# A change to a kernel

A Trainium2 kernel in raw Bass. Each change is traced through the code before it is run; then its result is given, and at the end why.

## The inputs

From the reference program:

~~~python
D_MODEL = 1024
BATCH = 1
SEQ = 1024
DEPTH = 1
CHUNK = 64
LEFT_CHUNKS = 8
BAND = (LEFT_CHUNKS + 1) * CHUNK
ATT_HEADS = 8
ATT_HEAD_DIM = 64
ATT_WIDTH = ATT_HEADS * ATT_HEAD_DIM
MAX_REL_DIST = 128
SGU_CHUNK = 128
SGU_GROUPS = 4
SGU_WIDTH = 512
SGU_GROUP_DIM = SGU_WIDTH // SGU_GROUPS
N_BRANCHES = 2
IN_WIDTH = 3 * ATT_WIDTH + 2 * SGU_WIDTH + N_BRANCHES * D_MODEL
D_FF = -(-(8 * D_MODEL) // (3 * 256)) * 256
EPS = 1e-6
_first_inputs = first_inputs
_narrow_inputs = first_inputs
D_PLE = 256
M_HEADS = 4
M_HEAD_DIM = 128
M_WIDTH = M_HEADS * M_HEAD_DIM
M_CONV = 5
M_CHUNK = 64
N_GATE = 4 * M_HEADS
A_HEADS = 8
A_KV_HEADS = 2
A_HEAD_DIM = 64
A_WIDTH = A_HEADS * A_HEAD_DIM
A_KV_WIDTH = A_KV_HEADS * A_HEAD_DIM
A_GROUP = A_HEADS // A_KV_HEADS
WINDOW = 128
A_BLOCK = 128
MIX_WIDTH = M_WIDTH + A_WIDTH
IN_WIDTH_2 = 4 * M_WIDTH + N_GATE + A_WIDTH + 2 * A_KV_WIDTH
D_FF_2 = ((-(-8 * D_MODEL // 3) + 255) // 256) * 256
ALPHA = (2 * DEPTH) ** 0.25
KW = 16
def setup_inputs(seed=0):
    out = dict(first_inputs(seed))
    for name, value in second_inputs(seed + 1).items():
        if name != "x":
            out[name + "_2"] = value
    for name, value in third_inputs(seed + 2).items():
        if name != "x":
            out[name + "_3"] = value
    return out
def setup_inputs(seed=0):
    import zlib
    import numpy as np
    out = dict(_drawn_inputs(seed))
    spreads = {}
    factors = {'conv_b_2': 35.832}
    for name, (base, spread) in spreads.items():
        noise = np.random.default_rng([zlib.crc32(name.encode()), seed]).standard_normal(out[name].shape)
        drawn = base * np.exp(spread * noise) if base else spread * noise
        out[name] = __import__('jax').numpy.asarray(drawn.astype(out[name].dtype))
    for name, factor in factors.items():
        out[name] = (out[name] * factor).astype(out[name].dtype)
    return out
~~~

## The kernel

This version passes the check below. Parts that the changes do not touch are left out, as marked.

~~~python
from contextlib import ExitStack, contextmanager
import numpy as np
import concourse.bass as bass
from concourse import mybir
F32 = mybir.dt.float32
F32R = mybir.dt.float32r
ALU = mybir.AluOpType
ACT = mybir.ActivationFunctionType
P = 128
TOK = 1024
HALF = 512
D = 1024
KT = D // P
TT = TOK // P
EPS = 1e-6
ALPHA = 2.0 ** 0.25
NEG = -1e30
class Buffers:
    def __init__(self, q_t, k_t, v_tok, v_t, scores, probs, probs_t, total, bias):
        self.q_t, self.k_t, self.v_tok, self.v_t, self.scores = q_t, k_t, v_tok, v_t, scores
        self.probs, self.probs_t, self.total, self.bias = probs, probs_t, total, bias
class Turns:
    def __init__(self, engine):
        self.engine, self.base, self.per, self.reg, self.start = engine, {}, {}, None, {}
        self.turn = self.block = 0
    def count(self, name):
        n = self.base.get(name, 0)
        return n if self.reg is None or not self.per.get(name) else self.reg * self.per[name] + n
    def next(self, name):
        self.base[name] = self.base.get(name, 0) + 1
        return self.count(name)
    def some(self, name):
        return self.base.get(name, 0) > 0
    @contextmanager
    def loop(self, times, **per):
        first, turn, block = dict(self.base), self.turn, self.block
        with self.engine.Fori(0, times) as i:
            self.reg, self.per = i, per
            yield i
        self.reg, self.per = None, {}
        for name in {*self.base, *first}:
            grown = self.base.get(name, 0) - first.get(name, 0)
            assert grown == per.get(name, 0), (name, grown, per.get(name, 0))
            self.base[name] = first.get(name, 0) + grown * times
        assert (self.turn - turn) % 2 == 0 and (self.block - block) % 2 == 0
class Chain:
    def __init__(self, engine, sem):
        self.engine, self.sem, self.n, self.waited = engine, sem, 0, 0
    def link(self, instruction):
        instruction.then_inc(self.sem, 1)
        self.n += 1
        return instruction
    def sync(self):
        if self.n > self.waited:
            self.engine.wait_ge(self.sem, self.n)
            self.waited = self.n
    def reset(self):
        self.sync()
        if self.n:
            self.engine.sem_clear(self.sem)
        self.n = self.waited = 0
PARAMS = [("norm_mix", 8), ("b_gate", 16), ("norm_ffn", 8), ("norm_final", 8),
          ("heads", 52), ("gate_b", 1), ("sink", 8),
          ("ln1_g", 8), ("ln1_b", 8), ("ln2_g", 8), ("ln2_b", 8),
          ("ln3_g", 8), ("glu", 136), ("b_z", 4), ("cln_g", 4), ("cln_b", 4),
          ("pw_b", 4), ("gn_conv", 4), ("pairs", 20), ("final_g", 8),
          ("eps6", 1), ("eps5", 1)]
COL, N_PARAMS = {}, 0
for _name, _n in PARAMS:
    COL[_name] = N_PARAMS
    N_PARAMS += _n
RESERVED = 16512
M_HEADS = 4
TAPS = 5
HEAD_PAR = 2 * (TAPS + 1) + 1
FFN_TILES = 22
FFN_PAIRS = FFN_TILES // 2
ATT_BIAS_1 = 640
HEADS = 8
HEAD_PAIRS = HEADS // 2
SGU_TILES = 4
CONV_TILES = 4
CONV_TAPS = 31
REACH = CONV_TAPS // 2
GLU_PAR = CONV_TAPS + 3
PAIR_PAR = 5
def keys_1(p):
    first = max(0, p - 4)
    return first * P, (p + 1 - first) * P, ATT_BIAS_1 - (p + 1 - first) * P
def keys_2(p):
    first, last = max(0, p - 1), min(TT - 1, p + 1)
    return first * P, (last + 1 - first) * P, (first - p + 1) * P
BIAS_3 = [(0, 512, 0), (0, 512, 512)] + [((p - 2) * P, 576, 1024) for p in range(2, 6)] \
    + [(512, 512, 1600), (512, 512, 2112)]
N_BIAS_3 = 2624
def keys_3(p):
    return BIAS_3[p]
def mixer_program(nc, x_t, blocks, n_blocks, params, consts, bias_1, bias_2, bias_3, sgu_rows, sgu_w, p_t,
                  out_t):
    with ExitStack() as ctx:
        def at(name, kib, shape, dtype=F32):
            return nc.alloc_sbuf_tensor_at(name, shape, dtype, offset=RESERVED + int(kib * 1024))
        ctx.enter_context(nc.sbuf_tensor("arena", [P, 52 * 1024 - 256], F32))
        raw = at("raw", 0, [P, 2, 1024])
        w_hi = at("w_hi", 8, [P, 2, 8, P], F32R)
        w_lo = at("w_lo", 16, [P, 2, 8, P], F32R)
        x_hi = at("x_hi", 24, [P, KT, TOK], F32R)
        x_lo = at("x_lo", 56, [P, KT, TOK], F32R)
        h = at("h", 88, [P, KT, TOK])
        par = at("par", 200, [P, N_PARAMS])
# ... lines 111 to 119 left out
        def attention_buffers(base, kib, probs_kib, bias_kib, bias_width):
            return Buffers(
                q_t=at(base + "q_t", kib, [P, TOK]), k_t=at(base + "k_t", kib + 4, [P, TOK]),
                v_tok=at(base + "v_tok", kib + 8, [P, TT, P]), v_t=at(base + "v_t", kib + 12, [P, TOK]),
                scores=at(base + "scores", kib + 12, [P, 2, 640]),
                probs_t=at(base + "probs_t", kib + 17, [P, 2, 2, 5, P]),
                total=at(base + "att_sum", kib + 27, [P, TOK]), probs=at(base + "probs", probs_kib, [P, 2, 2, 640]),
                bias=at(base + "bias", bias_kib, [P, 2, bias_width]))
# ... lines 128 to 198 left out
        acc_all = ctx.enter_context(nc.psum_tensor("acc", [P, 4 * TOK], F32))
        acc = [acc_all[:, s * TOK:(s + 1) * TOK] for s in range(2)]
        turned = [acc_all[:, 2 * TOK + b * HALF:2 * TOK + (b + 1) * HALF] for b in range(3)]
        att_out = acc_all[:, 2 * TOK + 3 * HALF:4 * TOK]
        def sem(name):
            return ctx.enter_context(nc.semaphore(name))
        raw_in = [sem("raw_in0"), sem("raw_in1")]
        hi_split, w_split, w_used = sem("hi_split"), sem("w_split"), sem("w_used")
        acc_full = [sem("acc_full0"), sem("acc_full1")]
        acc_free = [sem("acc_free0"), sem("acc_free1")]
        x_in = [sem(f"x_in{k}") for k in range(KT)]
        const_in, x_back, bias_in, sgu_in = sem("const_in"), sem("x_back"), sem("bias_in"), sem("sgu_in")
        mask_in, p_in, group_in, stored = sem("mask_in"), sem("p_in"), sem("group_in"), sem("stored")
        rows_ready, hi_ready, lo_ready = sem("rows_ready"), sem("hi_ready"), sem("lo_ready")
# ... lines 213 to 225 left out
        def col(name, k=0):
            return par[:, COL[name] + k:COL[name] + k + 1]
        block = ctx.enter_context(nc.Block())
        def claim(e, t):
            s = t.turn % 2
            if t.some(f"acc{s}"):
                e.wait_ge(acc_free[s], t.count(f"acc{s}"))
            return s
        def await_acc(e, t):
            s = t.turn % 2
            e.wait_ge(acc_full[s], t.next(f"acc{s}"))
            t.turn += 1
            return s
        def pass_acc(t, turns=1):
            for _ in range(turns):
                t.next(f"acc{t.turn % 2}")
                t.turn += 1
        def await_all_taken(e, t):
            for s in range(2):
                e.wait_ge(acc_free[s], t.count(f"acc{s}"))
        def take_block(pe, t):
            pe.wait_ge(w_split, t.next("block"))
            t.block += 1
            return (t.block - 1) % 2
        def take_turn(pe, t):
            t.next(f"acc{t.turn % 2}")
            t.turn += 1
        def product(pe, t, pieces, fresh, parts_from=None):
            s = claim(pe, t)
            last = len(pieces) - 1
            for n, (slot, tile, hi, lo) in enumerate(pieces):
                if parts_from is not None:
                    pe.wait_ge(lo_ready, parts_from + n + 1)
                for m, (w, part) in enumerate(((w_hi, hi), (w_hi, lo), (w_lo, hi))):
                    for half in range(2):
                        c = slice(half * HALF, (half + 1) * HALF)
                        ins = pe.matmul(acc[s][:, c], w[:, slot, tile, :], part[:, c],
                                        start=(n == 0 and m == 0), stop=(n == last and m == 2))
                        if fresh and n == 0 and m == 0 and half == 0:
                            ins.then_inc(w_used, 1)
            ins.then_inc(acc_full[s], 1)
            t.next(f"acc{s}")
            t.turn += 1
        def feature_block(pe, t, parts_from=None):
            slot = take_block(pe, t)
            product(pe, t, [(slot, k, x_hi[:, k, :], x_lo[:, k, :]) for k in range(KT)], True, parts_from)
        def block_part(pe, t, slot, s, first, after):
            for k in range(first, after):
                for m, (w, part) in enumerate(((w_hi, x_hi), (w_hi, x_lo), (w_lo, x_hi))):
                    for half in range(2):
                        c = slice(half * HALF, (half + 1) * HALF)
                        ins = pe.matmul(acc[s][:, c], w[:, slot, k, :], part[:, k, c],
                                        start=(k == 0 and m == 0), stop=(k == KT - 1 and m == 2))
                        if k == 0 and m == 0 and half == 0:
                            ins.then_inc(w_used, 1)
            if after == KT:
                ins.then_inc(acc_full[s], 1)
        def skip_block(pe, t):
            slot, s = take_block(pe, t), claim(pe, t)
            pe.matmul(acc[s][:, 0:P], w_hi[:, slot, 0, :], x_hi[:, 0, 0:P], start=True, stop=True).then_inc(w_used, 1)
        def turn_tiles(pe, t, source):
            s = claim(pe, t)
            for i in range(TT):
                ins = pe.transpose(acc[s][:, i * P:(i + 1) * P], source[:, i * P:(i + 1) * P], ident[:, :])
            ins.then_inc(acc_full[s], 1)
            take_turn(pe, t)
        def row_block(pe, t, operands):
            n = len(operands)
            for _ in range(n):
                slot = take_block(pe, t)
                for j in range(KT // n):
                    product(pe, t, [(slot, j * n + k, hi, lo) for k, (hi, lo) in enumerate(operands)], j == 0)
        def sum_squares(pe, t, tiles=KT, weights=None):
            s = claim(pe, t)
            for k in range(tiles):
                pe.wait_ge(squared, t.next("squared"))
                for half in range(2):
                    c = slice(half * HALF, (half + 1) * HALF)
                    ins = pe.matmul(acc[s][:, c], mean_w[:, :], square[:, k % 2, c],
                                    start=(k == 0), stop=(k == tiles - 1))
                if k < tiles - 1:
                    ins.then_inc(square_used, 1)
            ins.then_inc(acc_full[s], 1)
            t.next(f"acc{s}")
            t.turn += 1
        def split_hi(act, t, source, hi):
            act.activation(hi, source, ACT.Copy).then_inc(hi_ready, 1)
            t.next("hi_ready")
        def split_lo(dve, t, source, hi, lo):
            dve.wait_ge(hi_ready, t.next("hi_ready"))
            dve.tensor_tensor(lo, source, hi.bitcast(F32), ALU.subtract).then_inc(lo_ready, 1)
            t.next("lo_ready")
        def mean_of_sum(pe, t):
            pe.wait_ge(sum_ready, t.next("sum_ready"))
            s = claim(pe, t)
            for half in range(2):
                c = slice(half * HALF, (half + 1) * HALF)
                ins = pe.matmul(acc[s][:, c], mean_w[:, :], rstd[:, c], start=True, stop=True)
            ins.then_inc(acc_full[s], 1)
            take_turn(pe, t)
        def norm_tensor(pe, t, centre=False):
            mean_of_sum(pe, t)
            if centre:
                sum_squares(pe, t)
            else:
                for _ in range(KT):
                    t.next("squared")
        def inverse_root(act, ch, out, source, eps, scale=1.0):
            ch.link(act.activation(out, source, ACT.Ln, bias=col(eps), scale=scale))
            ch.sync()
            return act.activation(out, out, ACT.Exp, scale=-0.5)
        def squares(act, t, k, source):
            if k >= 2:
                act.wait_ge(square_used, t.next("square_used"))
            act.activation(square[:, k % 2, :], source, ACT.Square).then_inc(squared, 1)
        def square_to_sum(act, t, k):
            if k == 2 or k >= 4:
                t.next("square_used")
            if k >= 2:
                act.wait_ge(square_used, t.count("square_used"))
            act.activation(square[:, k % 2, :], h[:, k, :], ACT.Square).then_inc(squared, 1)
            if k == KT - 1:
                t.next("square_used")
        def norm_scalar(act, t, ch, mode, centre=False, rows=False, eps="eps6", beta=None,
                        summed=False):
            if centre:
# ... lines 352 to 359 left out
            elif not summed:
                if not rows and t.some("acc0"):
                    await_all_taken(act, t)
                    act.wait_ge(hi_ready, t.count("hi_ready"))
                first = not rows and not t.some("acc0")
                for k in range(KT):
                    if first:
# ... lines 367 to 423 left out
        def sum_next_square(dve, t, j):
            dve.wait_ge(squared, t.next("squared"))
            if j == 0:
                return
            if j > 1:
                dve.wait_ge(square_used, t.count("square_used"))
            old = next_sum[:, :] if j > 1 else square[:, 0, :]
            if j == KT - 1:
                dve.tensor_tensor(rstd[:, :], old, square[:, j % 2, :], ALU.add).then_inc(sum_ready, 1)
            else:
                dve.tensor_tensor(next_sum[:, :], old, square[:, j % 2, :], ALU.add).then_inc(square_used, 1)
                t.next("square_used")
        def norm_vector(dve, t, ch, mode, gain, centre=False, rows=False, summed=False):
# ... lines 437 to 462 left out
            if mode == "hold":
                t.next("hi_ready")
                dve.wait_ge(hi_ready, t.next("hi_ready"))
        def expect_parts(t, n):
            before = t.base.get("lo_ready", 0)
            for _ in range(n):
                t.next("hi_ready")
                t.next("lo_ready")
            return before
        def await_parts(pe, t, n):
            for _ in range(n):
                t.next("hi_ready")
                t.next("lo_ready")
            pe.wait_ge(lo_ready, t.count("lo_ready"))
        def att_tensor(pe, t, a, keys, next_block=True, joint=False):
            ahead = 1 if joint else 0
            def rows_of(side):
                return slice(64 * side, 64 * side + 64)
            def score(p):
                first, count, _ = keys(p)
                if joint:
                    s = claim(pe, t)
                    take_turn(pe, t)
                    for side in range(2):
                        ins = pe.matmul(acc[s][:, side * HALF:side * HALF + count],
                                        a.q_t[rows_of(side), p * P:(p + 1) * P],
                                        a.k_t[rows_of(side), first:first + count], start=True, stop=True)
                    ins.then_inc(acc_full[s], 1)
                    return
                slots = []
# ... lines 493 to 495 left out
                for c0 in range(0, count, 512):
                    c1 = min(count, c0 + 512)
                    for side in range(2):
                        ins = pe.matmul(acc[slots[side]][:, c0:c1], a.q_t[rows_of(side), p * P:(p + 1) * P],
                                        a.k_t[rows_of(side), first + c0:first + c1], start=True, stop=True)
                        if c1 == count:
                            ins.then_inc(acc_full[slots[side]], 1)
            def turn_probs(p):
                count = keys(p)[1]
                def turn(bank, side, c, at):
                    w = min(P, count - c * P)
                    return pe.transpose(turned[bank][0:w, at * P:(at + 1) * P],
                                        a.probs[:, p % 2, side, ahead + c * P:ahead + c * P + w], ident[:, :])
# ... lines 509 to 550 left out
        def window_vector_steps(dve, t, ch, a, keys, n):
# ... lines 552 to 554 left out
            def take_scores(p):
                _, count, bias_at = keys(p)
                own, s = 8 * (p % 2), await_acc(dve, t)
                for side in range(2):
                    ins = dve.tensor_tensor_reduce(
                        out=window_scores[:, p % 2, side, 1:1 + count],
                        in0=acc[s][:, side * HALF:side * HALF + count],
                        in1=a.bias[:, side, bias_at:bias_at + count], scale=-1.0,
                        scalar=small[:, 40 + 2 * n + side:41 + 2 * n + side], op0=ALU.add, op1=ALU.min,
                        accum_out=small[:, own + side:own + side + 1])
                    ins.then_inc(acc_free[s] if side else first_scored, 1)
            def norm_probs(p):
                count, own = keys(p)[1], 8 * (p % 2)
                for side in range(2):
                    dve.wait_ge(exp_done, t.next("exp_done"))
                    ch.link(dve.reciprocal(small[:, own + 4 + side:own + 5 + side],
                                           small[:, own + 2 + side:own + 3 + side]))
                    ch.sync()
                    probs = a.probs[:, p % 2, side, 1:1 + count]
                    dve.tensor_scalar(probs, probs, small[:, own + 4 + side:own + 5 + side], None, ALU.mult)\
                       .then_inc(p_ready, 1)
            for p in range(TT + 1):
# ... lines 577 to 580 left out
        def att_vector(dve, t, ch, a, keys):
            def take_scores(p):
                _, count, bias_at = keys(p)
                slots = [await_acc(dve, t) for _ in range(2)]
                ch.link(dve.memset(small[:, 60:61], 3e38))
                ch.sync()
                for side, s in enumerate(slots):
                    dve.tensor_tensor_reduce(
                        out=a.scores[:, side, 0:count], in0=acc[s][:, 0:count],
                        in1=a.bias[:, side, bias_at:bias_at + count], scale=-1.0,
                        scalar=small[:, 60:61], op0=ALU.add, op1=ALU.min,
                        accum_out=small[:, side:side + 1]).then_inc(acc_free[s], 1)
            def norm_probs(p):
                count = keys(p)[1]
                for side in range(2):
                    dve.wait_ge(exp_done, t.next("exp_done"))
                    ch.link(dve.reciprocal(small[:, 4 + side:5 + side], small[:, 2 + side:3 + side]))
                    ch.sync()
                    probs = a.probs[:, p % 2, side, 0:count]
                    dve.tensor_scalar(probs, probs, small[:, 4 + side:5 + side], None, ALU.mult).then_inc(p_ready, 1)
            for p in range(TT + 1):
                if p >= 1:
                    norm_probs(p - 1)
                if p < TT:
                    take_scores(p)
        def att_scalar(act, t, ch, a, keys, joint=False, bias=None):
            def exponential(p, side):
                count = keys(p)[1]
# ... lines 609 to 626 left out
            def copy_turned(p):
                count = keys(p)[1]
                for side in range(2):
                    full = min(4, count // P)
                    act.wait_ge(turned_full, t.next("turned_full"))
                    act.activation(a.probs_t[:, p % 2, side, 0:full, :],
                                   turned[side][:, 0:full * P].rearrange("p (c q) -> p c q", q=P), ACT.Copy)\
                        .then_inc(turned_copied, 1)
                if count > HALF:
                    w = count - HALF
                    act.wait_ge(turned_full, t.next("turned_full"))
                    act.activation(a.probs_t[0:w, p % 2, :, 4, :],
                                   turned[2][0:w, 0:2 * P].rearrange("p (s q) -> p s q", q=P), ACT.Copy)\
                        .then_inc(turned_copied, 1)
            def take_outputs(half):
                act.wait_ge(pv_done, t.next("pv_done"))
                if half == 0 and t.some("lo_ready"):
                    act.wait_ge(lo_ready, t.count("lo_ready"))
                func, offset = (ACT.Copy, 0.0) if bias is None else (ACT.Identity, bias)
                ch.link(act.activation(a.total[:, half * HALF:(half + 1) * HALF], att_out, func, bias=offset))
            for n in range(TT + 2):
                if n < TT:
                    for side in range(2):
                        exponential(n, side)
                if n in (5, 9):
                    take_outputs(n // 9)
                if 1 <= n <= TT:
                    copy_turned(n - 1)
            ch.sync()
        def add_rows(dve, t, ch):
            for j in range(KT):
                s = await_acc(dve, t)
                dve.tensor_tensor(h[:, j, :], h[:, j, :], acc[s], ALU.add).then_inc(acc_free[s], 1)
        def projections_tensor(pe, t):
            feature_block(pe, t)
            turn_tiles(pe, t, band.v_t)
            feature_block(pe, t)
            await_all_taken(pe, t)
        def qkv_scalar(act, t, a):
            for dst, scale in ((a.v_t[:, :], 1.0), (a.q_t[:, :], 0.125),
                               (a.v_tok[:, :, :].rearrange("p a b -> p (a b)"), 1.0), (a.k_t[:, :], 1.0)):
                s = await_acc(act, t)
                act.activation(dst, acc[s], ACT.Copy, scale=scale).then_inc(acc_free[s], 1)
        def att1_tensor(pe, t):
            feature_block(pe, t, parts_from=expect_parts(t, KT))
            with t.loop(2, acc0=20, acc1=20, block=6, p_ready=32, turned_copied=40, hi_ready=2, lo_ready=2):
                for _ in range(2):
                    projections_tensor(pe, t)
                    att_tensor(pe, t, band, keys_1)
                    t.next("hi_ready")
                    t.next("lo_ready")
        def att1_scalar(act, t, ch):
            ch.reset()
            with t.loop(2, acc0=20, acc1=20, turned_full=40, pv_done=4, hi_ready=2, lo_ready=2) as i:
                for q in range(2):
                    act.dma_start(band.bias[:, :, :], bias_1[bass.ds(2 * i + q, 1)].rearrange("a p s k -> p (a s) k"))\
                        .then_inc(bias_in, 16)
                    qkv_scalar(act, t, band)
                    att_scalar(act, t, ch, band, keys_1)
                    split_hi(act, t, band.total[:, :],
                             att_hi[:, bass.ds(2 * i + q, 1), :].rearrange("p a n -> p (a n)"))
                    t.next("lo_ready")
                ch.reset()
        def att1_vector(dve, t, ch):
            ch.reset()
            with t.loop(2, acc0=20, acc1=20, exp_done=32, bias_in=2, hi_ready=2, lo_ready=2) as i:
                for q in range(2):
                    pass_acc(t, 4)
                    dve.wait_ge(bias_in, t.next("bias_in") * 16)
                    att_vector(dve, t, ch, band, keys_1)
                    where = bass.ds(2 * i + q, 1)
                    split_lo(dve, t, band.total[:, :], att_hi[:, where, :].rearrange("p a n -> p (a n)"),
                             att_lo[:, where, :].rearrange("p a n -> p (a n)"))
                ch.reset()
        def sgu_tensor(pe, t):
            for pair in range(2):
                if pair:
                    feature_block(pe, t)
                feature_block(pe, t)
                turn_tiles(pe, t, vs_t[:, 0, :])
                turn_tiles(pe, t, vs_t[:, 1, :])
            with t.loop(2, acc0=1, acc1=1, block=2):
                feature_block(pe, t)
                feature_block(pe, t)
            pe.wait_ge(sgu_w_ready, 1)
            pe.wait_ge(ln_ready, TT)
            for g in range(SGU_TILES):
                if g == 2:
                    feature_block(pe, t)
                s = claim(pe, t)
                for n in range(TT):
                    ins = pe.matmul(acc[s][:, n * P:(n + 1) * P], vs_tok[:, n, g * P:(g + 1) * P], sgu_wt[:, g, :],
                                    start=True, stop=True)
                ins.then_inc(acc_full[s], 1)
                t.next(f"acc{s}")
                t.turn += 1
            feature_block(pe, t)
            await_parts(pe, t, SGU_TILES)
        def gate_biases(act, ch, n):
            for branch in range(2):
                ch.link(act.activation(small[:, 56 + branch:57 + branch],
                                       par[:, bass.ds(n + COL["b_gate"] + 8 * branch, 1)], ACT.Copy))
            ch.reset()
        def take_gate(act, t, branch):
            s = await_acc(act, t)
            act.activation(gate[:, branch, :], acc[s], ACT.Sigmoid, bias=small[:, 56 + branch:57 + branch])\
               .then_inc(acc_free[s], 1)
# ... lines 734 to 799 left out
        def merge_gates_tensor(pe, t):
            feature_block(pe, t)
            feature_block(pe, t)
        def merge_branches_tensor(pe, t):
            slot = take_block(pe, t)
            product(pe, t, [(slot, k, att_hi[:, k, :], att_lo[:, k, :]) for k in range(4)], True)
            product(pe, t, [(slot, 4 + k, sgu_hi[:, k, :], sgu_lo[:, k, :]) for k in range(4)], False)
        def merge_rows_tensor(pe, t):
            await_parts(pe, t, 1)
            row_block(pe, t, [(part_hi[:, :], part_lo[:, :])])
        def merge_tensor(pe, t):
            merge_branches_tensor(pe, t)
            with t.loop(KT - 1, acc0=6, acc1=6, block=4, hi_ready=1, lo_ready=1):
                merge_gates_tensor(pe, t)
                merge_rows_tensor(pe, t)
                merge_branches_tensor(pe, t)
            merge_rows_tensor(pe, t)
        def merge_gates_scalar(act, t, ch, n):
            gate_biases(act, ch, n)
            act.wait_ge(lo_ready, t.count("lo_ready"))
            for branch in range(2):
                take_gate(act, t, branch)
        def merge_branches_scalar(act, t):
            pass_acc(t, 2)
            act.wait_ge(rows_ready, t.next("rows_ready"))
            split_hi(act, t, gate[:, 0, :], part_hi[:, :])
            t.next("lo_ready")
        def merge_scalar(act, t, ch):
            merge_branches_scalar(act, t)
            ch.reset()
            with t.loop(KT - 1, acc0=6, acc1=6, rows_ready=1, hi_ready=1, lo_ready=1) as i:
                merge_gates_scalar(act, t, ch, i + 1)
                pass_acc(t, KT)
                merge_branches_scalar(act, t)
        def merge_branches_vector(dve, t, ch):
            for branch in range(2):
                s = await_acc(dve, t)
                dve.tensor_tensor(gate[:, branch, :], gate[:, branch, :], acc[s], ALU.mult).then_inc(acc_free[s], 1)
            for s in range(2):
                dve.wait_ge(acc_free[s], t.count(f"acc{s}"))
            dve.tensor_tensor(gate[:, 0, :], gate[:, 0, :], gate[:, 1, :], ALU.add).then_inc(rows_ready, 1)
            split_lo(dve, t, gate[:, 0, :], part_hi[:, :], part_lo[:, :])
        def merge_vector(dve, t, ch):
            merge_branches_vector(dve, t, ch)
            dve.wait_ge(x_back, 16)
            with t.loop(KT - 1, acc0=6, acc1=6, hi_ready=1, lo_ready=1):
                pass_acc(t, 2)
                add_rows(dve, t, ch)
                merge_branches_vector(dve, t, ch)
        def ffn_tensor(pe, t):
            before = expect_parts(t, KT)
            for j in range(4):
                feature_block(pe, t, parts_from=before if j == 0 else None)
            with t.loop(FFN_PAIRS - 1, acc0=6, acc1=6, block=6, hi_ready=2, lo_ready=2):
                feature_block(pe, t)
                await_parts(pe, t, 2)
                row_block(pe, t, [(hid_hi[:, k, :], hid_lo[:, k, :]) for k in range(2)])
                for _ in range(3):
                    feature_block(pe, t)
            await_parts(pe, t, 2)
            row_block(pe, t, [(hid_hi[:, k, :], hid_lo[:, k, :]) for k in range(2)])
        def hidden_scalar(act, t, rows):
            for k in range(2):
                s = await_acc(act, t)
                if t.some("lo_ready"):
                    act.wait_ge(lo_ready, t.count("lo_ready"))
                act.activation(act_g[:, :], acc[s], ACT.Silu).then_inc(acc_free[s], 1)
                if k == 0 and rows:
                    pass_acc(t, KT)
                s = t.turn % 2
                pass_acc(t)
                act.wait_ge(acc_free[s], t.count(f"acc{s}"))
                split_hi(act, t, hid[:, :], hid_hi[:, k, :])
                t.next("lo_ready")
        def ffn_scalar(act, t, ch):
            hidden_scalar(act, t, False)
            with t.loop(FFN_PAIRS - 1, acc0=6, acc1=6, hi_ready=2, lo_ready=2):
                hidden_scalar(act, t, True)
        def hidden_vector(dve, t, ch, rows):
            for k in range(2):
                g = t.turn % 2
                pass_acc(t)
                gates = t.count(f"acc{g}")
                if k == 0 and rows:
                    add_rows(dve, t, ch)
                dve.wait_ge(acc_free[g], gates)
                s = await_acc(dve, t)
                dve.wait_ge(lo_ready, t.count("lo_ready"))
                dve.tensor_tensor(hid[:, :], act_g[:, :], acc[s], ALU.mult).then_inc(acc_free[s], 1)
                dve.wait_ge(acc_free[s], t.count(f"acc{s}"))
                split_lo(dve, t, hid[:, :], hid_hi[:, k, :], hid_lo[:, k, :])
        def ffn_vector(dve, t, ch):
            hidden_vector(dve, t, ch, False)
            with t.loop(FFN_PAIRS - 1, acc0=6, acc1=6, hi_ready=2, lo_ready=2):
                hidden_vector(dve, t, ch, True)
        def gates_tensor(pe, t):
            feature_block(pe, t, parts_from=expect_parts(t, KT))
            feature_block(pe, t)
            feature_block(pe, t)
            pe.wait_ge(rows_done, 3)
            s = claim(pe, t)
            for half, rows in enumerate((c_rows, m_rows)):
                for n in range(TT):
                    ins = pe.transpose(acc[s][:, half * HALF + n * 64:half * HALF + (n + 1) * 64],
                                       rows[:, n * P:(n + 1) * P], ident[0:64, 0:64])
            ins.then_inc(acc_full[s], 1)
            t.next(f"acc{s}")
            t.turn += 1
            pe.wait_ge(rows_done, 4)
            s = claim(pe, t)
            pe.matmul(acc[s][:, 0:HALF], mean_w[0:64, :], g_diag[:, :, :].rearrange("p a b -> p (a b)"),
                      start=True, stop=True).then_inc(acc_full[s], 1)
            t.next(f"acc{s}")
            t.turn += 1
        def conv_inputs(act, t):
            for part in range(2):
                s = await_acc(act, t)
                act.activation(conv_in[:, part, 4:TOK + 4], acc[s], ACT.Copy).then_inc(acc_free[s], 1)
        def gates_scalar(act, t, ch):
            act.dma_start(masks[:, :, :], consts[:, 2 * P:4 * P].rearrange("p (a b) -> p a b", b=P)).then_inc(mask_in, 16)
# ... lines 920 to 927 left out
            s = await_acc(act, t)
            ch.link(act.activation(c_col[:, :, :].rearrange("p a b -> p (a b)"), acc[s][:, 0:HALF], ACT.Copy))
            act.activation(em_col[:, :, :, :].rearrange("p a b c -> p (a b c)"), acc[s][:, HALF:TOK], ACT.Exp)\
               .then_inc(acc_free[s], 1)
            s = await_acc(act, t)
            act.activation(g_all[:, :, :].rearrange("p a b -> p (a b)"), acc[s][:, 0:HALF], ACT.Copy,
                           scale=float(D)).then_inc(acc_free[s], 1)
            ch.sync()
        def gates_vector(dve, t, ch):
# ... lines 937 to 942 left out
            ch.sync()
            ch.link(dve.tensor_scalar(log_f[:, :], f_rows[:, :], -1.0, None, ALU.mult))
            ch.sync()
            dve.tensor_tensor(soft[:, :], f_rows[:, :], log_f[:, :], ALU.max).then_inc(rows_done, 1)
# ... lines 947 to 951 left out
            ch.sync()
            forward, backward = (slice(0, 32), slice(None)), (slice(32, 64), slice(None, None, -1))
            for at_ in (forward, backward):
                ch.link(dve.tensor_tensor_scan(m_rows[at_], log_f[at_], gate_rows[at_], 0.0, ALU.add, ALU.max))
# ... lines 956 to 959 left out
            dve.tensor_tensor(c_rows[:, :], gate_rows[0:64, :], b_rows[:, :], ALU.subtract).then_inc(rows_done, 1)
            dve.tensor_scalar(m_rows[:, :], m_rows[:, :], -1.0, None, ALU.mult).then_inc(rows_done, 1)
            for n in range(TT):
                for rows, end in ((slice(0, 32), n * P + P - 1), (slice(32, 64), n * P)):
                    ins = dve.tensor_scalar(g_diag[rows, n, :], ident[rows, 0:64], b_rows[rows, end:end + 1], None,
                                            ALU.mult)
                    if n == TT - 1 and end == n * P:
                        ins.then_inc(rows_done, 1)
                    else:
# ... lines 969 to 990 left out
        NUM = [acc_all[:, 2 * TOK:3 * TOK], acc_all[:, 3 * TOK:4 * TOK]]
        def head_tensor(pe, t, rows):
# ... lines 993 to 1009 left out
            for way in range(2):
                s = claim(pe, t)
                for half in range(2):
                    c = slice(half * HALF, (half + 1) * HALF)
                    ins = pe.matmul(acc[s][:, c], pick[:, way, :], r_rows[:, c], start=True, stop=True)
                ins.then_inc(acc_full[s], 1)
                t.next(f"acc{s}")
                t.turn += 1
            for _ in range(2):
                pe.wait_ge(conv_ready, t.next("conv_ready"))
            def score(i):
                s = claim(pe, t)
                for j in range(TT):
                    ins = pe.matmul(acc[s][:, j * P:(j + 1) * P], conv_out[:, 1, j * P:(j + 1) * P],
                                    conv_out[:, 0, i * P:(i + 1) * P], start=True, stop=True)
                ins.then_inc(acc_full[s], 1)
                t.next(f"acc{s}")
                t.turn += 1
# ... lines 1028 to 1051 left out
        def head_scalar(act, t, ch, rows):
            act.wait_ge(head_ready, t.next("head_ready"))
            if rows:
                conv_inputs(act, t)
            def conv_silu(part):
                act.wait_ge(conv_summed, t.next("conv_summed"))
                act.activation(conv_out[:, part, :], conv_out[:, part, :], ACT.Silu,
                               bias=head_par[:, TAPS + part * (TAPS + 1):TAPS + 1 + part * (TAPS + 1)])\
                   .then_inc(conv_ready, 1)
# ... lines 1061 to 1093 left out
        def head_vector(dve, t, ch, head, rows):
# ... lines 1095 to 1112 left out
            for part in range(2):
                if part and rows:
                    add_rows(dve, t, ch)
                if taken:
                    dve.wait_ge(*taken[part])
                for j in range(TAPS):
                    shifted = conv_in[:, part, 2 + j:2 + j + TOK]
# ... lines 1120 to 1134 left out
            def arguments(i):
                for way in range(2):
                    ins = dve.scalar_tensor_tensor(out=wts[:, i % 3, i + way, :], in0=r_all[:, way, i * P:(i + 1) * P],
                                                   scalar=a_head[:, way, i, i:i + 1], in1=masks[:, way, :],
                                                   op0=ALU.add, op1=ALU.add)
                    ch.link(ins) if way == 0 else ins.then_inc(args_ready, 1)
            def weights(i):
                dve.wait_ge(w_exp, t.next("w_exp"))
                s = await_acc(dve, t)
                for way in range(2):
                    j0, j1 = (0, i + 1) if way == 0 else (i, TT)
                    w = wts[:, i % 3, j0 + way:j1 + way, :].rearrange("p a b -> p (a b)")
                    ins = dve.scalar_tensor_tensor(out=w, in0=acc[s][:, j0 * P:j1 * P], scalar=float(P) ** -0.5, in1=w,
                                                   op0=ALU.mult, op1=ALU.mult)
                    ch.link(ins) if way == 0 else ins.then_inc(acc_free[s], 1)
# ... lines 1150 to 1190 left out
        def mlstm_tensor(pe, t):
            head_tensor(pe, t, False)
            with t.loop(M_HEADS - 1, acc0=11, acc1=11, block=6, hi_ready=1, lo_ready=1, pick_ready=1, conv_ready=2,
                        num=10, h_ready=1):
                head_tensor(pe, t, True)
        def mlstm_scalar(act, t, ch):
            head_scalar(act, t, ch, False)
            with t.loop(M_HEADS - 1, acc0=11, acc1=11, hi_ready=1, lo_ready=1, head_ready=1, conv_summed=2,
                        num=10, args_ready=8, cols_ready=1, soft_ready=1):
                head_scalar(act, t, ch, True)
        def mlstm_vector(dve, t, ch):
            head_vector(dve, t, ch, 0, False)
            ch.reset()
            with t.loop(M_HEADS - 1, acc0=11, acc1=11, hi_ready=1, lo_ready=1, head_ready=1, w_exp=8,
                        num=10, soft_ready=1) as i:
                head_vector(dve, t, ch, i + 1, True)
                ch.reset()
# ... lines 1208 to 1222 left out
        def take_total(act, t, ch, a, hi):
            split_hi(act, t, a.total[:, :], hi)
            t.next("lo_ready")
# ... lines 1226 to 1254 left out
        def ple_tensor(pe, t):
            await_parts(pe, t, 2)
            row_block(pe, t, [(p_hi[:, k, :], p_lo[:, k, :]) for k in range(2)])
            with t.loop(KT // 2, acc0=1, acc1=1, block=2):
                feature_block(pe, t)
                feature_block(pe, t)
# ... lines 1261 to 1271 left out
            def gates(first):
                for q in range(2):
                    if not first:
                        act.wait_ge(ple_used, t.next("ple_used"))
                    s = await_acc(act, t)
                    act.activation(ple_gate[:, q, :], acc[s], ACT.Sigmoid).then_inc(acc_free[s], 1)
# ... lines 1278 to 1300 left out
        def glu_tensor(pe, t):
            before = expect_parts(t, KT)
            with t.loop(CONV_TILES // 2, acc0=2, acc1=2, block=4):
                for j in range(4):
                    feature_block(pe, t, parts_from=before if j == 0 else None)
            with t.loop(CONV_TILES // 2, acc0=1, acc1=1, block=2):
                for _ in range(2):
                    feature_block(pe, t)
        def glu_scalar(act, t, ch):
            with t.loop(CONV_TILES // 2, acc0=2, acc1=2, head_ready=1):
                act.wait_ge(head_ready, t.next("head_ready"))
                for q in range(2):
                    act.wait_ge(acc_free[(t.turn + 1) % 2], t.count(f"acc{(t.turn + 1) % 2}"))
                    s = await_acc(act, t)
                    act.activation(sigmoid[:, q, :], acc[s], ACT.Sigmoid, bias=glu_par[:, q, GLU_PAR - 1:GLU_PAR])\
                       .then_inc(acc_free[s], 1)
                    pass_acc(t)
            for j in range(CONV_TILES):
                s = await_acc(act, t)
                act.activation(z_conv[j], acc[s], ACT.Silu, bias=col("b_z", j)).then_inc(acc_free[s], 1)
# ... lines 1321 to 1351 left out
        def conv_tensor(pe, t):
            pe.wait_ge(conv_done, 1)
            s = claim(pe, t)
            for k in range(CONV_TILES):
                for half in range(2):
                    c = slice(half * HALF, (half + 1) * HALF)
                    ins = pe.matmul(acc[s][:, c], mean_w[:, :], conv_sum[:, k, c], start=(k == 0), stop=(k == CONV_TILES - 1))
            ins.then_inc(acc_full[s], 1)
            take_turn(pe, t)
            sum_squares(pe, t, CONV_TILES)
# ... lines 1362 to 1370 left out
        def group_sums(pe, t, squares_of):
            pe.wait_ge(group_in, 16)
            pe.wait_ge(squared, t.next("squared"))
            s = claim(pe, t)
            for half in range(2):
                c = slice(half * HALF, (half + 1) * HALF)
                ins = pe.matmul(acc[s][:, c], group_w[:, :], squares_of[:, c], start=True, stop=True)
            ins.then_inc(acc_full[s], 1)
            take_turn(pe, t)
        def conv_scalar(act, t, ch):
# ... lines 1381 to 1398 left out
            def square_group(g):
                act.activation(square3[:, g % 3, :], y_conv[:, g, :], ACT.Square).then_inc(squared, 1)
# ... lines 1401 to 1418 left out
        def gate_group(dve, ch, t, y, root, gain, z):
            ch.link(dve.scalar_tensor_tensor(out=y, in0=y, scalar=gain, in1=root, op0=ALU.mult, op1=ALU.mult))
            ch.sync()
            dve.tensor_tensor(y, y, z, ALU.mult).then_inc(rows_ready, 1)
# ... lines 1423 to 1450 left out
        def near_projections(pe, t, first):
            feature_block(pe, t)
            if not first:
                group_sums(pe, t, near_square[:, :])
            turn_tiles(pe, t, local.v_t)
            feature_block(pe, t)
            feature_block(pe, t)
        def near_rows(pe, t):
            await_parts(pe, t, 1)
            row_block(pe, t, [(att2_hi[:, :], att2_lo[:, :])])
# ... lines 1461 to 1475 left out
            def take(dst, func, scale=1.0, bias=0.0):
                s = await_acc(act, t)
                act.activation(dst, acc[s], func, scale=scale, bias=bias).then_inc(acc_free[s], 1)
            def take_root():
                s = await_acc(act, t)
                inverse_root(act, ch, near_square[:, :], acc[s], "eps6").then_inc(acc_free[s], 1)
            def split_gated():
                act.wait_ge(rows_ready, t.next("rows_ready"))
                split_hi(act, t, local.total[:, :], att2_hi[:, :])
                t.next("lo_ready")
# ... lines 1486 to 1504 left out
            def outputs():
                act.activation(near_square[:, :], local.total[:, :], ACT.Square).then_inc(squared, 1)
# ... lines 1507 to 1522 left out
            def gated_outputs():
                t.next("squared")
                s = t.turn % 2
                pass_acc(t)
                dve.wait_ge(acc_free[s], t.count(f"acc{s}"))
                gate_group(dve, ch, t, local.total[:, :], near_square[:, :], pair_par[:, 4:5], z_att[:, :])
                split_lo(dve, t, local.total[:, :], att2_hi[:, :], att2_lo[:, :])
# ... lines 1530 to 1545 left out
        def _(sp):
            sp.dma_start(raw[:, 0, :], blocks[0]).then_inc(raw_in[0], 16)
            sp.dma_start(raw[:, 1, :], blocks[1]).then_inc(raw_in[1], 16)
            with sp.Fori(1, n_blocks // 2) as i:
                for slot in range(2):
                    sp.wait_ge(w_split, 2 * i - 1 + slot)
                    sp.dma_start(raw[:, slot, :], blocks[bass.ds(2 * i + slot, 1)].rearrange("a p n -> p (a n)"))\
                      .then_inc(raw_in[slot], 16)
        @block.gpsimd
        def _(pool):
# ... lines 1556 to 1561 left out
            def split_block(slot):
                whole = raw[:, slot, :]
                hi = w_hi[:, slot, :, :].rearrange("p a b -> p (a b)")
                pool.tensor_tensor(hi, whole, nothing, ALU.add).then_inc(hi_split, 1)
                return whole, hi, w_lo[:, slot, :, :].rearrange("p a b -> p (a b)")
# ... lines 1567 to 1571 left out
            with pool.Fori(1, n_blocks // 2) as i:
                for slot in range(2):
                    pool.wait_ge(w_used, 2 * i + slot)
                    pool.wait_ge(raw_in[slot], 16 * i + 16)
                    whole, hi, lo = split_block(slot)
# ... lines 1577 to 1656 left out
def tile(w, k, n):
    return w[k * P:(k + 1) * P, n * P:(n + 1) * P]
def column_block(w, n):
    return w[:, n * P:(n + 1) * P].reshape(KT, P, P).transpose(1, 0, 2)
def row_blocks(w, k, n=1):
    parts = w[k * P:(k + n) * P].reshape(n, P, KT, P).transpose(1, 2, 0, 3)
    return [parts[:, g * (KT // n):(g + 1) * (KT // n)].reshape(P, KT, P) for g in range(n)]
def ffn_blocks(w_in, w_out):
    hidden = w_in.shape[1] // 2 // P
    for i in range(hidden // 2 + 1):
        columns = [c for k in (2 * i, 2 * i + 1) if k < hidden for c in (k, hidden + k)]
        rows = row_blocks(w_out, 2 * i - 2, 2) if i else []
        yield from [column_block(w_in, c) for c in columns[:1]] + rows + [column_block(w_in, c) for c in columns[1:]]
# ... lines 1670 to 1686 left out
def spread_gates(v):
    out = np.zeros(v.shape[:-1] + (P,), np.float32)
    for group in range(4):
        out[..., 32 * group:32 * group + M_HEADS] = v[..., M_HEADS * group:M_HEADS * (group + 1)]
    return out
# ... lines 1692 to 1735 left out
def near_bias(rpb):
    table = np.full((HEADS, P, N_BIAS_3), NEG, np.float32)
    for p in (0, 1, 2, 6, 7):
        first, count, at = BIAS_3[p]
        q, k = p * P + np.arange(P)[:, None], first + np.arange(count)[None, :]
        row, column, key_row, key_column = q // 64, q % 64, k // 64, k % 64
        row_start, column_start = np.clip(row - 4, 0, 8), np.clip(column - 8, 0, 48)
        seen = (key_row >= row_start) & (key_row < row_start + 8) \
            & (key_column >= column_start) & (key_column < column_start + 16)
        row_at, column_at = np.clip(key_row - row + 7, 0, 14), np.clip(key_column - column + 15, 0, 30)
        table[:, :, at:at + count] = np.where(seen, rpb[:, row_at, column_at], np.float32(NEG))
    return np.ascontiguousarray(table.reshape(HEAD_PAIRS, 2, P, N_BIAS_3).transpose(0, 2, 1, 3))
def window_bias():
    q, k = np.arange(P)[:, None], np.arange(3 * P)[None, :] - P
    distance = np.abs(k - q).astype(np.float32)
    slopes = np.exp2(-np.arange(1, HEADS + 1, dtype=np.float32))
    table = np.where(distance <= P, -slopes[:, None, None] * distance, np.float32(NEG))
    return np.ascontiguousarray(table.reshape(2, HEAD_PAIRS, P, 3 * P).transpose(1, 2, 0, 3))
def per_feature(v):
    return np.asarray(v).reshape(-1, P).T
def banded_bias(rel_bias):
    q, k = np.arange(P)[:, None], np.arange(ATT_BIAS_1)[None, :]
    distance = np.clip(q - (k - 512), -128, 128) + 128
    key_chunk, query_chunk = k // 64 - 8, q // 64
    seen = (key_chunk <= query_chunk) & (key_chunk >= query_chunk - 8)
    table = np.where(seen[None], rel_bias[:, distance], np.float32(NEG))
    return np.ascontiguousarray(table.reshape(HEAD_PAIRS, 2, P, ATT_BIAS_1).transpose(0, 2, 1, 3))
_INS = ["x_t", "blocks", "params", "consts", "bias_1", "bias_2", "bias_3", "sgu_rows", "sgu_w", "p_t"]
def kernel(**inputs):
# ... lines 1765 to 1775 left out
    def put(name, columns):
        columns = np.asarray(columns)
        params[:, COL[name]:COL[name] + columns.shape[1]] = columns
# ... lines 1779 to 1819 left out
    refs = {n: nc.dram_tensor(n, arrays[n].shape, F32, kind="ExternalInput").ap() for n in _INS}
    out_t = nc.dram_tensor("out_t", (D, TOK), F32, kind="ExternalOutput").ap()
# ... lines 1822 to 1825 left out
~~~

## The check

Each version is built for the chip and then run in the instruction-level simulator with its race detector on. The run must end, and the outputs must be finite and agree with the reference within bounds. A version can fail by a data race, a semaphore race, a deadlock, NaN or inf, wrong values, a read of memory that it has not written, or a refusal by the build. The simulator fills memory that was never written with NaN and refuses most reads of bytes that still belong to an earlier tile.

## Change 1, to the kernel above

~~~diff
--- before.py
+++ after.py
@@ -72,6 +72,7 @@
 RESERVED = 16512
 M_HEADS = 4
 TAPS = 5
+PAIR_LAG = 2
 HEAD_PAR = 2 * (TAPS + 1) + 1
 FFN_TILES = 22
 FFN_PAIRS = FFN_TILES // 2
@@ -280,6 +281,31 @@
                             ins.then_inc(w_used, 1)
             if after == KT:
                 ins.then_inc(acc_full[s], 1)
+        def feature_pair(pe, t, parts_from):
+            slots, accs = [], []
+            def begin():
+                slots.append(take_block(pe, t))
+                accs.append(claim(pe, t))
+                take_turn(pe, t)
+            def tile_of(b, k):
+                for m, (w, part) in enumerate(((w_hi, x_hi), (w_hi, x_lo), (w_lo, x_hi))):
+                    for half in range(2):
+                        c = slice(half * HALF, (half + 1) * HALF)
+                        ins = pe.matmul(acc[accs[b]][:, c], w[:, slots[b], k, :], part[:, k, c],
+                                        start=(k == 0 and m == 0), stop=(k == KT - 1 and m == 2))
+                        if (b, k, m, half) in ((0, 0, 0, 0), (1, KT - 1 - PAIR_LAG, 0, 0)):
+                            ins.then_inc(w_used, 1)
+                if k == KT - 1:
+                    ins.then_inc(acc_full[accs[b]], 1)
+            begin()
+            for k in range(KT + PAIR_LAG):
+                if k == PAIR_LAG:
+                    begin()
+                if k < KT:
+                    pe.wait_ge(lo_ready, parts_from + k + 1)
+                    tile_of(0, k)
+                if k >= PAIR_LAG:
+                    tile_of(1, k - PAIR_LAG)
         def skip_block(pe, t):
             slot, s = take_block(pe, t), claim(pe, t)
             pe.matmul(acc[s][:, 0:P], w_hi[:, slot, 0, :], x_hi[:, 0, 0:P], start=True, stop=True).then_inc(w_used, 1)
@@ -658,7 +684,6 @@
                 s = await_acc(dve, t)
                 dve.tensor_tensor(h[:, j, :], h[:, j, :], acc[s], ALU.add).then_inc(acc_free[s], 1)
         def projections_tensor(pe, t):
-            feature_block(pe, t)
             turn_tiles(pe, t, band.v_t)
             feature_block(pe, t)
             await_all_taken(pe, t)
@@ -668,11 +693,12 @@
                 s = await_acc(act, t)
                 act.activation(dst, acc[s], ACT.Copy, scale=scale).then_inc(acc_free[s], 1)
         def att1_tensor(pe, t):
-            feature_block(pe, t, parts_from=expect_parts(t, KT))
+            feature_pair(pe, t, expect_parts(t, KT))
             with t.loop(2, acc0=20, acc1=20, block=6, p_ready=32, turned_copied=40, hi_ready=2, lo_ready=2):
                 for _ in range(2):
                     projections_tensor(pe, t)
                     att_tensor(pe, t, band, keys_1)
+                    feature_block(pe, t)
                     t.next("hi_ready")
                     t.next("lo_ready")
         def att1_scalar(act, t, ch):
@@ -702,7 +728,7 @@
             for pair in range(2):
                 if pair:
                     feature_block(pe, t)
-                feature_block(pe, t)
+                    feature_block(pe, t)
                 turn_tiles(pe, t, vs_t[:, 0, :])
                 turn_tiles(pe, t, vs_t[:, 1, :])
             with t.loop(2, acc0=1, acc1=1, block=2):
@@ -847,9 +873,9 @@
                 add_rows(dve, t, ch)
                 merge_branches_vector(dve, t, ch)
         def ffn_tensor(pe, t):
-            before = expect_parts(t, KT)
-            for j in range(4):
-                feature_block(pe, t, parts_from=before if j == 0 else None)
+            feature_pair(pe, t, expect_parts(t, KT))
+            for _ in range(2):
+                feature_block(pe, t)
             with t.loop(FFN_PAIRS - 1, acc0=6, acc1=6, block=6, hi_ready=2, lo_ready=2):
                 feature_block(pe, t)
                 await_parts(pe, t, 2)
@@ -893,8 +919,7 @@
             with t.loop(FFN_PAIRS - 1, acc0=6, acc1=6, hi_ready=2, lo_ready=2):
                 hidden_vector(dve, t, ch, True)
         def gates_tensor(pe, t):
-            feature_block(pe, t, parts_from=expect_parts(t, KT))
-            feature_block(pe, t)
+            feature_pair(pe, t, expect_parts(t, KT))
             feature_block(pe, t)
             pe.wait_ge(rows_done, 3)
             s = claim(pe, t)
~~~

### Trace

1. Hunks in order.
 - `PAIR_LAG = 2` is a new constant.
 - `feature_pair` is new. It runs two blocks interleaved over both `w_hi`/`w_lo` slots and both `acc` regions, and uses `w_split`, `w_used`, `lo_ready`, `acc_free` and `acc_full`.
 - `projections_tensor` loses its leading `feature_block`.
 - `att1_tensor` starts with a pair and gains a `feature_block` after `att_tensor`.
 - `sgu_tensor` moves its second `feature_block` under `if pair`.
 - `ffn_tensor` becomes a pair plus two blocks.
 - `gates_tensor` becomes a pair plus one block.

2. Schedule of the pair. Call its blocks A and B, with zero-based stream indices b and b+1.
 - Trips k=0,1: wait `lo_ready >= parts_from+1`, then `+2`, and run A0, A1.
 - Trip 2: `begin()` for B, then A2, B0.
 - Trip 5: A5, B3. Trip 7: A7, B5.
 - Trips 8, 9: B6, B7 only, with no `lo_ready` wait.
 
 B reads tile k-2, whose part was already awaited by A (B7 on trip 9 was covered by `parts_from + 8` on trip 7). No part is read early.

3. Is a weight slot overwritten while in use? Pool does `pool.wait_ge(w_used, 2 * i + slot)` before splitting block n=2i+slot into slot n%2, so count n must mean that block n-2 is finished.
 - The increment at `(0, 0, 0, 0)` makes the count b+1. Block b-1 precedes it in PE order, so block b+1 may take that slot.
 - The increment at `(1, KT - 1 - PAIR_LAG, 0, 0)` is `(1, 5, 0, 0)`, first matmul of B5 on trip 7. On that trip `tile_of(0, 7)` is issued first, so A is finished when the count is b+2. Block b+2 may then take A's slot.
 - B itself is protected until count b+3, which the next block's first matmul supplies through `if fresh and n == 0 ...`, after B7.
 
 The Trainium skill's page on TensorE says that matmuls start and complete in program order, and PE-side LDWEIGHTS pull-ahead only brings weight reads earlier. The increment is attached to a matmul, not to a nop. The lag and the index agree exactly: tile 4 would have fired on trip 6, before A7, but the code names tile 5.

4. Can the second `begin()` deadlock? It waits `w_split >= b+2`. Pool needs `w_used >= b+1` for block b+1, which A0's first matmul gives on trip 0, before trip 2. The raw DMA for block b+1 waits `w_split >= b`, met by block b-1's split. So B's weights do not depend on B. For b=0 both first blocks lie outside the printed loop from i=1; that prologue is left out but unchanged.

5. Could B's earlier `claim` wait for something PE still owes? B claims `acc` of the opposite parity to A. Its previous occupant is the turn before A, normally the norm's mean or square sum. That data was full before A started. Its consumer frees it either before or during normalisation; `norm_scalar` and `norm_vector` are partly left out. A free placed as late as the last normalised tile would still only delay trip 2, because producing `lo_ready` parts needs no later PE instruction in the printed `split_hi`/`split_lo`. The acc consumers take turns in order, and A is taken after the norm's region. No cycle appears.

6. Turn bookkeeping. `claim` uses `t.turn % 2` before `take_turn` raises both the count and the turn. A claims s, B claims 1-s. For B, `t.count` is the number of earlier uses of that region, as in `product`. `t.some` is still evaluated before the increment. `take_turn` comes before the matmuls, but the stored `accs[b]` keeps the region. `acc_full` is raised once for A at A7 and once for B at B7, in turn order, so `await_acc` sees the same sequence.

7. PSUM groups. Each `acc[s]` is 1024 fp32 columns, two banks: `acc[0]` is banks 0-1, `acc[1]` banks 2-3. Each half is one 512-column bank. `start` is set on k=0, m=0 for each half and nowhere else, so each bank sees one clearing matmul. A and B are open together, but in different banks. The Trainium skill's page on PSUM says the clear covers only the bank of the output, so B0's start does not touch A's sums. `stop` falls on k=7, m=2 for both halves. Each sum has the same 24 terms in the same order as `product`. Readers of A's banks during B use other banks than B writes.

8. Does `att1_tensor` keep its stream? Before: V0, [Q, turn, K, att with the next block] four times, then the second block of the sgu stage. After: (V0,Q0), [turn, K, att with the next block, Q'] four times. Unrolled, Q' of trip n is the Q that opened trip n+1. Q' of the fourth trip is the block that opened `sgu_tensor` for pair 0, now removed by `if pair`. Between those old and new positions stand only `t.next("hi_ready")` and `t.next("lo_ready")`, which emit nothing, and, for the second pair of each trip, the loop's own back edge or exit. So the order of waits and matmuls after the first pair is unchanged, and host block order needs no change.

9. Loop constants. Per head pair: turn 1, K 1, `att_tensor` 17 (16 scores and the next block, from 20 before), Q' 1, total 20. Two per trip give 40 turns, acc0=20, acc1=20. Blocks: K, next, Q' =3, twice 6, matching `block=6`. Parities stay even. At loop entry this stage has used two turns and two blocks instead of one, and the base counts carry this: on trip 1 the first claim waits for base+20, matching 20 frees per trip.

10. `turn_tiles(pe, t, band.v_t)` has no wait except its claim. Is v_t written? V at turn n, Q at n+1, turn at n+2, so the claim waits for the free of turn n, raised by ACT's copy into `a.v_t`. The first pair keeps this: V0 is A, Q0 is B. The same distance holds in sgu: blocks at n and n+1, `vs_t` 0 at n+2, `vs_t` 1 at n+3. The unseen `sgu_scalar` receives the same turn order as before.

11. `qkv_scalar` takes v_t, q_t, v_tok, k_t: A, B, turn, K. It agrees.

12. `ffn_tensor`: pair + 2 = 4 blocks, 4 turns. `hidden_scalar` takes A, and `hidden_vector` B. The third block claims A's region; its Silu waits `lo_ready` of all eight parts, which PE does not hold back. `gates_tensor`: pair + 1 = 3 blocks. The transposes behind `rows_done` remain after them. `expect_parts` is evaluated as the argument, once, before the waits, with the same base.

13. Operand rules: the same F32R operands as `block_part`, 512 columns per matmul, no new buffer. `w_used` and `acc_full` never land on the same matmul. Bodies of `att_tensor`, `norm_vector` and `head_tensor` are partly left out, and nothing is inferred from them beyond the turn total.

14. Weighing. The riskiest access is Pool's refill of A's slot while the pair is running. It closes on `(1, KT - 1 - PAIR_LAG, 0, 0)`, which follows `tile_of(0, 7)`. The remaining risk is the early claim for B against the unseen norm code. The forecast is that the changed kernel passes.

Verdict before the run: it passes the check (chance of passing: 92 in 100).

### Result

The version passed the check. It also gave the right result on a Trainium2 chip.

## Why change 1 passed

A near version failed with a data race:

~~~text
RaceCondition: Single-core race (core 0)
WRITE(w_lo_51) without proper synchronization with prior op READ(w_lo_51) which is PE instruction #80, but this WRITE is only synchronized with PE instructions through #79.
Prior Instruction I-320 :  PE Matmult out=[dt.float32@acc_set+1536:[[4096, 128], [1, 512]]] in=[dt.float32r@x_hi_52_set+7680:[[8192, 128], [1, 512]], dt.float32r@w_lo_51_set+896:[[2048, 128], [1, 128]]] start_tensor_calc=False stop_tensor_calc=True tile_size=(128, 128) tile_position=(0, 0)  update:S[acc_full1]++1
[cut]
~~~

From that version to this one:

~~~diff
--- before.py
+++ after.py
@@ -284,5 +284,5 @@
         def feature_pair(pe, t, parts_from):
             slots, accs = [], []
-            for _ in range(2):
+            def begin():
                 slots.append(take_block(pe, t))
                 accs.append(claim(pe, t))
@@ -294,9 +294,12 @@
                         ins = pe.matmul(acc[accs[b]][:, c], w[:, slots[b], k, :], part[:, k, c],
                                         start=(k == 0 and m == 0), stop=(k == KT - 1 and m == 2))
-                        if b == 0 and ((k == 0 and m == 0 and half == 0) or (k == KT - 1 and m == 2 and half == 0)):
+                        if (b, k, m, half) in ((0, 0, 0, 0), (1, KT - 1 - PAIR_LAG, 0, 0)):
                             ins.then_inc(w_used, 1)
                 if k == KT - 1:
                     ins.then_inc(acc_full[accs[b]], 1)
+            begin()
             for k in range(KT + PAIR_LAG):
+                if k == PAIR_LAG:
+                    begin()
                 if k < KT:
                     pe.wait_ge(lo_ready, parts_from + k + 1)
~~~

The tightest point is Pool's refill of A's weight slot. Pool waits `pool.wait_ge(w_used, 2 * i + slot)`, so the second increment of a pair must mean that every matmul of A is finished.

In the passing version it sits on `(1, KT - 1 - PAIR_LAG, 0, 0)`, the first matmul of B5. That is issued on trip 7, after `tile_of(0, k)` has issued all of A7. The Trainium skill's TensorE page says matmuls start and complete in program order, so its completion covers A's last read.

The near version put the increment on A's own tile at `k == KT - 1 and m == 2 and half == 0`. One matmul, half 1, still reads that weight tile. The message names it: `w_lo_51_set+896` is slot 0, tile 7 (7 × 128), `x_hi_52_set+7680` is 7 × 1024 + 512, and it updates `acc_full1`. It is PE instruction #80, while the write is ordered only through #79. The writer is likely Pool's low-part split of the next block for that slot; the message does not print it.

The rule comes from the message and Pool's wait: a release must follow the last read. Moving the second `begin()` to trip 2 delays B's waits; it does not close this race.

The trace in hindsight. Step 3 decided it: it placed the second increment on B5 after A7, and saw that tile 4 would fire on trip 6, too early. That is the line whose earlier form failed. Step 5 rested on left-out norm code for when the opposite region is freed, and step 4 on the left-out prologue; steps 8 to 10 took parts of `att_tensor` and `sgu_scalar` on trust from the turn total. The simulator run settles that no deadlock or wrong order arises there, and the chip gave the right result.

To carry over. When two blocks are interleaved and one semaphore count frees a weight slot, check that the freeing increment sits on or after the very last matmul that reads the slot, both halves counted, and recheck it against the lag constant.
